# Layer-norm statistics: reordered tensor-engine sums, norm parts spread between weight tiles, later mean subtraction on the vector engine

A Trainium2 kernel in raw Bass, reviewed for correctness before it was run.

## The reference

~~~python
import math
import jax, jax.numpy as jnp
from jax import lax
import numpy as np
D_MODEL = 1024
BATCH = 1
SEQ = 512
DEPTH = 2
CHUNK = 64
N_MIXERS = 2
N_A = (DEPTH + 1) // 2
N_B = DEPTH // 2
N_HEADS_A = 16
HEAD_DIM_A = D_MODEL // N_HEADS_A
Q_BLOCK = 128
D_RNN = D_MODEL
N_BLOCKS_B = 8
BLOCK_B = D_RNN // N_BLOCKS_B
CONV_B = 4
LRU_C = 8.0
D_FF = 2816
CONV_F = 3
D_PLE = 256
LN_EPS = 1e-5
ALPHA = (2.0 * DEPTH) ** 0.25
BETA = (8.0 * DEPTH) ** -0.25
kernel_name = "fox_rglru_deepnorm_convffn_hybrid"
def layer_norm(x, g, b):
    xf = x.astype(jnp.float32)
    mu = jnp.mean(xf, axis=-1, keepdims=True)
    xc = xf - mu
    var = jnp.mean(xc * xc, axis=-1, keepdims=True)
    y = xc * lax.rsqrt(var + LN_EPS) * g.astype(jnp.float32) + b.astype(jnp.float32)
    return y.astype(x.dtype)
def causal_dwconv(x, w, b):
    k, c = w.shape
    y = lax.conv_general_dilated(
        x, w[:, None, :].astype(x.dtype), window_strides=(1,), padding=[(k - 1, 0)],
        dimension_numbers=("NWC", "WIO", "NWC"), feature_group_count=c)
    return y + b.astype(x.dtype)
def forgetting_attention(x, w_in, b_f, w_out):
    bsz, s, _ = x.shape
    h, dh = N_HEADS_A, HEAD_DIM_A
    proj = x @ w_in
    q, k, v, fg = jnp.split(proj, [D_MODEL, 2 * D_MODEL, 3 * D_MODEL], axis=-1)
    q = q.reshape(bsz, s, h, dh).transpose(0, 2, 1, 3)
    k = k.reshape(bsz, s, h, dh).transpose(0, 2, 1, 3)
    v = v.reshape(bsz, s, h, dh).transpose(0, 2, 1, 3)
    log_f = jax.nn.log_sigmoid((fg + b_f).astype(jnp.float32))
    c = jnp.cumsum(log_f, axis=1).transpose(0, 2, 1)
    n_blk = s // Q_BLOCK
    qb = q.reshape(bsz, h, n_blk, Q_BLOCK, dh).transpose(2, 0, 1, 3, 4)
    cb = c.reshape(bsz, h, n_blk, Q_BLOCK).transpose(2, 0, 1, 3)
    pos_k = jnp.arange(s)
    scale = 1.0 / math.sqrt(dh)
    def one_block(args):
        q_i, c_i, i = args
        logits = jnp.einsum("bhqd,bhkd->bhqk", q_i, k).astype(jnp.float32) * scale
        logits = logits + c_i[..., None] - c[:, :, None, :]
        pos_q = i * Q_BLOCK + jnp.arange(Q_BLOCK)
        mask = pos_k[None, :] <= pos_q[:, None]
        logits = jnp.where(mask, logits, -jnp.inf)
        probs = jax.nn.softmax(logits, axis=-1)
        return jnp.einsum("bhqk,bhkd->bhqd", probs.astype(v.dtype), v)
    o = lax.map(one_block, (qb, cb, jnp.arange(n_blk)))
    o = o.transpose(1, 0, 3, 2, 4).reshape(bsz, s, D_MODEL)
    return o @ w_out
def rglru_block(x, w_in, conv_w, conv_b, w_a, b_a, w_i, b_i, lam, w_out):
    bsz, s, _ = x.shape
    proj = x @ w_in
    xb, gb = jnp.split(proj, [D_RNN], axis=-1)
    xb = causal_dwconv(xb, conv_w, conv_b)
    xh = xb.reshape(bsz, s, N_BLOCKS_B, BLOCK_B)
    r = jax.nn.sigmoid(jnp.einsum("bsnc,ncd->bsnd", xh, w_a) + b_a).reshape(bsz, s, D_RNN)
    ig = jax.nn.sigmoid(jnp.einsum("bsnc,ncd->bsnd", xh, w_i) + b_i).reshape(bsz, s, D_RNN)
    log_a = -LRU_C * r.astype(jnp.float32) * jax.nn.softplus(-lam.astype(jnp.float32))
    a = jnp.exp(log_a)
    mult = jnp.sqrt(-jnp.expm1(2.0 * log_a))
    u = mult * (ig * xb).astype(jnp.float32)
    def combine(left, right):
        a1, b1 = left
        a2, b2 = right
        return a1 * a2, a2 * b1 + b2
    _, hseq = lax.associative_scan(combine, (a, u), axis=1)
    y = hseq.astype(x.dtype) * jax.nn.gelu(gb)
    return y @ w_out
def conv_ffn(x, w_up, conv_w, conv_b, w_down):
    hdn = x @ w_up
    hdn = causal_dwconv(hdn, conv_w, conv_b)
    val, gate = jnp.split(hdn, [D_FF], axis=-1)
    return (jax.nn.gelu(gate) * val) @ w_down
def setup_inputs(seed: int = 0) -> dict:
    key = jax.random.key(seed)
    ks = jax.random.split(key, 32)
    f32 = jnp.float32
    nrm = lambda k, shape, sc: jax.random.normal(k, shape, f32) * sc
    x = nrm(ks[0], (BATCH, SEQ, D_MODEL), 1.0)
    p = nrm(ks[1], (DEPTH, BATCH, SEQ, D_PLE), 1.0)
    col_scale = jnp.concatenate([
        jnp.ones((2 * D_MODEL,), f32),
        jnp.full((D_MODEL,), BETA, f32),
        jnp.full((N_HEADS_A,), 0.1, f32)])
    a_w_in = nrm(ks[2], (N_A, D_MODEL, 3 * D_MODEL + N_HEADS_A), D_MODEL ** -0.5) * col_scale
    a_b_f = jnp.linspace(1.0, 6.0, N_HEADS_A, dtype=f32)[None, :] + nrm(ks[3], (N_A, N_HEADS_A), 0.1)
    a_w_out = nrm(ks[4], (N_A, D_MODEL, D_MODEL), D_MODEL ** -0.5 * BETA)
    b_w_in = nrm(ks[5], (N_B, D_MODEL, 2 * D_RNN), D_MODEL ** -0.5)
    b_conv_w = nrm(ks[6], (N_B, CONV_B, D_RNN), CONV_B ** -0.5)
    b_conv_b = nrm(ks[7], (N_B, D_RNN), 0.02)
    b_w_a = nrm(ks[8], (N_B, N_BLOCKS_B, BLOCK_B, BLOCK_B), BLOCK_B ** -0.5)
    b_b_a = nrm(ks[9], (N_B, N_BLOCKS_B, BLOCK_B), 0.02)
    b_w_i = nrm(ks[10], (N_B, N_BLOCKS_B, BLOCK_B, BLOCK_B), BLOCK_B ** -0.5)
    b_b_i = nrm(ks[11], (N_B, N_BLOCKS_B, BLOCK_B), 0.02)
    a_pow_c = jax.random.uniform(ks[12], (N_B, D_RNN), f32, 0.9, 0.999)
    a_base = a_pow_c ** (1.0 / LRU_C)
    b_lam = jnp.log(a_base) - jnp.log1p(-a_base)
    b_w_out = nrm(ks[13], (N_B, D_RNN, D_MODEL), D_RNN ** -0.5 * BETA)
    f_w_up = nrm(ks[14], (DEPTH, D_MODEL, 2 * D_FF), D_MODEL ** -0.5)
    f_conv_w = nrm(ks[15], (DEPTH, CONV_F, 2 * D_FF), CONV_F ** -0.5)
    f_conv_b = nrm(ks[16], (DEPTH, 2 * D_FF), 0.02)
    f_w_down = nrm(ks[17], (DEPTH, D_FF, D_MODEL), D_FF ** -0.5 * BETA)
    ln1_g = 1.0 + nrm(ks[18], (DEPTH, D_MODEL), 0.02)
    ln1_b = nrm(ks[19], (DEPTH, D_MODEL), 0.02)
    ln2_g = 1.0 + nrm(ks[20], (DEPTH, D_MODEL), 0.02)
    ln2_b = nrm(ks[21], (DEPTH, D_MODEL), 0.02)
    ple_w = nrm(ks[22], (DEPTH, D_PLE, D_MODEL), D_PLE ** -0.5 * BETA)
    ple_gate_w = nrm(ks[23], (DEPTH, D_MODEL, D_MODEL), D_MODEL ** -0.5)
    ple_gate_b = nrm(ks[24], (DEPTH, D_MODEL), 0.02)
    return {"x": x, "p": p,
            "a_w_in": a_w_in, "a_b_f": a_b_f, "a_w_out": a_w_out,
            "b_w_in": b_w_in, "b_conv_w": b_conv_w, "b_conv_b": b_conv_b,
            "b_w_a": b_w_a, "b_b_a": b_b_a, "b_w_i": b_w_i, "b_b_i": b_b_i,
            "b_lam": b_lam, "b_w_out": b_w_out,
            "f_w_up": f_w_up, "f_conv_w": f_conv_w, "f_conv_b": f_conv_b, "f_w_down": f_w_down,
            "ln1_g": ln1_g, "ln1_b": ln1_b, "ln2_g": ln2_g, "ln2_b": ln2_b,
            "ple_w": ple_w, "ple_gate_w": ple_gate_w, "ple_gate_b": ple_gate_b}
def reference(x, p, a_w_in, a_b_f, a_w_out,
              b_w_in, b_conv_w, b_conv_b, b_w_a, b_b_a, b_w_i, b_b_i, b_lam, b_w_out,
              f_w_up, f_conv_w, f_conv_b, f_w_down,
              ln1_g, ln1_b, ln2_g, ln2_b,
              ple_w, ple_gate_w, ple_gate_b):
    for i in range(DEPTH):
        j = i // N_MIXERS
        if i % N_MIXERS == 0:
            m = forgetting_attention(x, a_w_in[j], a_b_f[j], a_w_out[j])
        else:
            m = rglru_block(x, b_w_in[j], b_conv_w[j], b_conv_b[j], b_w_a[j], b_b_a[j],
                            b_w_i[j], b_b_i[j], b_lam[j], b_w_out[j])
        x = layer_norm(ALPHA * x + m, ln1_g[i], ln1_b[i])
        ff = conv_ffn(x, f_w_up[i], f_conv_w[i], f_conv_b[i], f_w_down[i])
        x = layer_norm(ALPHA * x + ff, ln2_g[i], ln2_b[i])
        gate = jax.nn.sigmoid(x @ ple_gate_w[i] + ple_gate_b[i])
        x = x + gate * (p[i] @ ple_w[i])
    return x
_drawn_inputs = setup_inputs
def setup_inputs(seed=0):
    import zlib
    import numpy as np
    out = dict(_drawn_inputs(seed))
    spreads = {}
    factors = {'b_conv_b': 2.724, 'b_b_a': 64.0, 'b_b_i': 52.981, 'f_conv_b': 6.27, 'ple_gate_b': 8.0}
    for name, (base, spread) in spreads.items():
        noise = np.random.default_rng([zlib.crc32(name.encode()), seed]).standard_normal(out[name].shape)
        drawn = base * np.exp(spread * noise) if base else spread * noise
        out[name] = __import__('jax').numpy.asarray(drawn.astype(out[name].dtype))
    for name, factor in factors.items():
        out[name] = (out[name] * factor).astype(out[name].dtype)
    return out
~~~

## The kernel before

This version passed the check below.

Parts that the change does not touch are left out, as marked.

~~~python
from contextlib import ExitStack
import concourse.bass as bass
from concourse import mybir
F32 = mybir.dt.float32
F32R = mybir.dt.float32r
BF16 = mybir.dt.bfloat16
ALU = mybir.AluOpType
ACT = mybir.ActivationFunctionType
AX_X = mybir.AxisListType.X
P = 128
SEQ = 512
D_MODEL = 1024
DEPTH = 2
HEADS = 16
HEAD_DIM = D_MODEL // HEADS
D_FF = 2816
D_PLE = 256
CONV_F = 3
CONV_B = 4
LN_EPS = 1e-5
ALPHA = (2.0 * DEPTH) ** 0.25
KT = D_MODEL // P
FT = D_FF // P
PAIRS = HEADS // 2
QT = SEQ // P
UNIT = KT * P
TOGETHER = 5
OUT_TOGETHER = (5, 7)
SHIFT_TILES = 3
SLOTS = 4
TURN_AT = 2
FIRST_AT = (1, 1, 4, 5, 6)
SECOND_AT = (0, 0, 2, 3, 4)
PARTS_AT = 5
PLE_AT = (0, 1, 3)
MASKED = -3.0e38
LOG1P_TERMS = [1.0 / (2 * n + 1) for n in range(9)]
COLS = {}
def _columns():
    at = 0
    for layer in range(DEPTH):
        for name, n in (("ln1_g", KT), ("ln1_b", KT), ("ln2_g", KT), ("ln2_b", KT), ("gate_b", KT),
                        ("conv", 2 * FT * (CONV_F + 1))):
            COLS[name, layer] = at
            at += n
    for name, n in (("rg_conv", KT * (CONV_B + 1)), ("rg_ba", KT), ("rg_bi", KT), ("rg_lam", KT)):
        COLS[name] = at
        at += n
    return at
N_COLS = _columns()
class Phase:
    def __init__(self, slots, iters, widths, first, filled, lead):
        self.slots, self.iters, self.widths, self.first, self.filled, self.lead = (
            slots, iters, widths, first, filled, lead)
    def unit(self, i, r):
        return i * len(self.slots) + (self.first + r)
    def fills(self, i, r):
        s = self.slots[r]
        return i * self.slots.count(s) + (self.filled[s] + self.slots[:r + 1].count(s))
    def slot_free(self, i, r):
        return i * len(self.slots) + (self.first + r + 1 + SLOTS - self.lead[r])
    def done(self, i, r):
        return i * len(self.slots) + (self.first + r + 1 + SLOTS)
def plan():
    whole = [UNIT]
    down = [8 * P, 7 * P, 7 * P]
    want = [("qkv", [0, 1, 2], PAIRS, whole), ("out0", [0, 1, 2, 3], 2, whole),
            ("up0", [0, 1, 2, 3], 2 * FT // 4, whole), ("down0", [0, 1, 2] * 2, KT // 2, down),
            ("ple0", [0, 1], 1, whole), ("gate0", [2, 3, 0, 1], 2, whole),
            ("rg", [2, 3, 0, 1], 2 * KT // 4, whole), ("out1", [2, 3, 0, 1], 2, whole),
            ("up1", [2, 3, 0, 1], 2 * FT // 4, whole), ("down1", [2, 3, 0] * 2, KT // 2, down),
            ("ple1", [2, 3], 1, whole), ("gate1", [0, 1, 2, 3], 2, whole)]
    phases, first, last, filled = {}, 0, [-SLOTS] * SLOTS, [0] * SLOTS
# ... lines 74 to 85 left out
def hybrid_trunk_kernel(nc, xT, pT, w_square, w_down, w_forget, b_forget, w_lru, columns, outT):
    phases = plan()
    with ExitStack() as ctx:
        def sem(name):
            return ctx.enter_context(nc.semaphore(name))
        start = (nc.sbuf_base + 63) // 64 * 64
        size = 207 * 1024
        ctx.enter_context(nc.sbuf_tensor("arena", [P, size // 4], F32))
        at = [start]
        def place(name, shape, dt, where=None):
            n = 4 if dt != BF16 else 2
            for k in shape[1:]:
# ... lines 98 to 170 left out
        banks = [ctx.enter_context(nc.psum_tensor(f"bank{n}", [P, SEQ], F32)) for n in range(8)]
        c_dram = nc.dram_tensor("forget_rows", (HEADS, SEQ), F32, kind="Internal").ap()
# ... lines 173 to 245 left out
        def _(pool):
# ... lines 247 to 249 left out
            pool.memset(mean_of[:], 1.0 / D_MODEL)
            pool.memset(less_shift[:], -1.0 / P)
            pool.memset(ident[:], 1.0)
            pool.memset(ident_bf[:], 1.0)
# ... lines 254 to 264 left out
            for ph in phases.values():
                with pool.Fori(0, ph.iters) as i:
                    for r, s in enumerate(ph.slots):
# ... lines 268 to 271 left out
                        pool.drain()
                        pool.tensor_scalar(w_hi[:, s, 0:w], stage[:, s, 0:w], 1.0, 0.0, ALU.mult, ALU.add)
                        pool.drain()
                        pool.tensor_tensor(w_lo[:, s, 0:w], stage[:, s, 0:w], w_hi[:, s, 0:w].bitcast(F32),
                                           ALU.subtract).then_inc(unit_split, 1)
        @block.tensor
        def _(pe):
            pe.sem_inc(unit_used, SLOTS)
            def unit_ready(ph, i, r):
                pe.wait_ge(unit_split, ph.done(i, r))
            def three(out, s, c, m_hi, m_lo, first, last):
                pe.matmul(out, w_hi[:, s, c:c + P], m_hi, start=first, stop=False)
                pe.matmul(out, w_hi[:, s, c:c + P], m_lo, start=False, stop=False)
                return pe.matmul(out, w_lo[:, s, c:c + P], m_hi, start=False, stop=last)
            def whole_tile(ph, i, r, bank, hi, lo, beside={}):
                unit_ready(ph, i, r)
                for k in range(KT):
                    if k - 1 in beside:
                        beside[k - 1]()
                    mm = three(banks[bank][:], ph.slots[r], k * P, hi[:, k, :], lo[:, k, :], k == 0, k == KT - 1)
                mm.then_inc(unit_used, 1)
            def norm_shift(n):
                pe.wait_ge(part_sum, n + 1)
                pe.matmul(banks[6][:], shift_of[:], part_total[:], start=True, stop=True).then_inc(shift_done, 1)
            def token_sums(c, src, weights, start, stop):
                for t in range(QT):
                    mm = pe.matmul(banks[6][:, c + t:c + t + 1], src[:, t * P:(t + 1) * P], weights,
                                   start=start and t == 0, stop=stop, skip_group_check=True)
                return mm
            def norm_parts(n):
                pe.wait_ge(parts_ready, n + 1)
                pe.matmul(banks[7][:], mean_of[:], total[:], start=True, stop=False)
                token_sums(0, shift, less_shift[:], True, False)
                token_sums(0, total, mean_of[:, 0:1], False, False)
                token_sums(QT, squares, mean_of[:, 0:1], False, False)
            def norm_mean(n):
                pe.wait_ge(sum_ready, n + 1)
                pe.matmul(banks[7][:], mean_of[:], x[:, KT - 1, :], start=False, stop=True).then_inc(mean_done, 1)
                token_sums(0, x[:, KT - 1, :], mean_of[:, 0:1], False, True)
            def norm_square(n):
                pe.wait_ge(square_done, (n + 1) * KT)
                token_sums(QT, dist[:, (KT - 1) % 2, :], mean_of[:, 0:1], False, True).then_inc(var_done, 1)
            def norm_spread(n):
                for t in range(QT):
                    pe.wait_ge(diag_ready, n * QT + t + 1)
                    mm = pe.matmul(banks[6][:, t * P:(t + 1) * P], mean_of[:], dist[:, 0, t * P:(t + 1) * P],
                                   start=True, stop=True, skip_group_check=True)
                mm.then_inc(spread_done, 1)
            pe.wait_ge(inputs_loaded, 64)
            pe.wait_ge(consts_set, 1)
            for k in range(KT):
                mm = pe.matmul(banks[0][0:HEADS, :], wf[:, k, :], x[:, k, :], start=(k == 0), stop=(k == KT - 1))
            mm.then_inc(fg_done, 1)
            qkv = phases["qkv"]
            S_AT = [(3, 384), (4, 0), (3, 0), (2, 0)]
            def project(j, r, bank, beside={}):
                whole_tile(qkv, j, r, bank, x_hi, x_lo, beside)
            def scores(j, h):
                pe.wait_ge(exp_ready, j * 8 + (h * 4))
                if h == 0:
                    pe.wait_ge(q_read, j + 1)
                    pe.wait_ge(kv_read, j * 2 + 2)
                    pe.wait_ge(row_loaded, j * 16 + 16)
                for t in (3, 2, 0, 1):
                    bank, c = S_AT[t]
                    w = (t + 1) * P
                    pe.matmul(banks[bank][:, c:c + w], q_ext[0:HEAD_DIM + 1, h, t * P:(t + 1) * P],
                              k_ext[0:HEAD_DIM + 1, h, 0:w], start=True, stop=False, skip_group_check=True)
                    mm = pe.matmul(banks[bank][:, c + w - P:c + w], ident_bf[:], mask_bf[:], start=False,
                                   stop=True, skip_group_check=True)
                mm.then_inc(s_done, 1)
            PT_AT = [(5, 0), (6, 0), (5, 0), (5, 256)]
            def turn_probs(j, h, step):
                if step == 0:
                    pe.wait_ge(probs_ready, j * 2 + (h + 1))
                pe.wait_ge(pt_read, j * 6 + (h * 3 + max(step, 1)))
                for kt in ((0,), (1,), (2, 3))[step]:
                    bank, c = PT_AT[kt]
                    for t in range(kt, QT):
                        a0 = (t * (t + 1) // 2 + kt) * P
                        mm = pe.transpose(banks[bank][:, c + (t - kt) * P:c + (t - kt + 1) * P],
                                          probs[:, h, a0:a0 + P], ident[:])
                mm.then_inc(pt_done, 1)
            def sum_values(j, h, tiles):
                if h == 0 and tiles[0] == 0:
                    pe.wait_ge(vt_read, j + 1)
                for kt in tiles:
                    w, c0 = (QT - kt) * P, sum(QT - t for t in range(kt)) * P
                    pe.wait_ge(pt_read, j * 6 + (h * 3 + min(kt, 2) + 2))
                    mm = pe.matmul(banks[7][h * HEAD_DIM:(h + 1) * HEAD_DIM, kt * P:SEQ],
                                   v_tok[:, kt, h * HEAD_DIM:(h + 1) * HEAD_DIM], probs_t[:, c0:c0 + w],
                                   start=(kt == 0), stop=(kt == QT - 1), skip_group_check=True)
                if tiles[-1] == QT - 1:
                    mm.then_inc(pv_done, 1)
            def turn_values(j):
                pe.wait_ge(kv_read, j * 2 + 2)
                pe.wait_ge(o_read, j + 1)
                for t in range(QT):
                    mm = pe.transpose(banks[7][:, t * P:(t + 1) * P], v_chan[:, t * P:(t + 1) * P], ident[:])
                mm.then_inc(vt_done, 1)
# ... lines 372 to 385 left out
            with pe.Fori(1, PAIRS) as j:
                scores(j - 1, 0)
                pe.wait_ge(kv_read, j * 2)
                project(j, 0, 0, {TURN_AT: lambda: turn_values(j - 1)})
                scores(j - 1, 1)
                project(j, 1, 1, head(j - 1, 0, FIRST_AT))
                pe.wait_ge(q_read, j + 1)
                project(j, 2, 0, head(j - 1, 1, SECOND_AT))
            EARLY_OUT = [(k, r) for r in range(3) for k in range(KT - 1)]
            def early_out(r, beside):
                unit_ready(phases["out0"], 0, r)
                for k, _ in EARLY_OUT[:KT - 1]:
                    if r == 0:
                        pe.wait_ge(mix_lo_ready, k + 1)
                    three(banks[r][:], phases["out0"].slots[r], k * P, mix_hi[:, k, :], mix_lo[:, k, :],
                          k == 0, False)
                    if k in beside:
                        beside[k]()
            scores(PAIRS - 1, 0)
            pe.wait_ge(kv_read, PAIRS * 2)
            early_out(0, {TURN_AT: lambda: turn_values(PAIRS - 1)})
            scores(PAIRS - 1, 1)
            early_out(1, head(PAIRS - 1, 0, FIRST_AT))
            pe.wait_ge(exp_ready, PAIRS * 8)
            early_out(2, head(PAIRS - 1, 1, SECOND_AT))
            def square_phase(name, hi, lo, ready, count, together, between=None, bank_free=None, started=(),
                             beside_last={}):
                ph = phases[name]
                for r in range(4):
                    unit_ready(ph, 0, r)
                    pe.wait_ge(tile_read[name], r + 1)
                steps = [(k, r) for k in range(together) for r in range(4)]
                steps += [(k, r) for r in range(4) for k in range(together, KT)]
                steps = [step for step in steps if step not in started]
                waited = set()
                for k, r in steps:
                    if k == 0 and bank_free is not None:
                        bank_free(r)
                    if k not in waited:
                        waited.add(k)
                        pe.wait_ge(ready, count + k + 1)
                    mm = three(banks[r][:], ph.slots[r], k * P, hi[:, k, :], lo[:, k, :], k == 0, k == KT - 1)
                    if k == KT - 1:
                        mm.then_inc(unit_used, 1)
                if between is not None:
                    between()
                with pe.Fori(1, ph.iters) as i:
                    for r in range(4):
                        pe.wait_ge(tile_read[name], i * 4 + (r + 1))
                        whole_tile(ph, i, r, r, hi, lo, beside_last if r == 3 else {})
            def down_tile(name, layer, i, half, beside=None):
                ph = phases[name]
                pe.wait_ge(tile_read[name], i * 2 + (half + 1))
                k = 0
                for part in range(3):
                    r = half * 3 + part
                    unit_ready(ph, i, r)
                    for c in range(ph.widths[r] // P):
                        if k >= FT - 4:
                            pe.wait_ge(h_lo_ready, layer * FT + 2 + k + 1)
                        mm = three(banks[half][:], ph.slots[r], c * P, h_hi[:, k, :], h_lo[:, k, :],
                                   k == 0, k == FT - 1)
                        k += 1
                    mm.then_inc(unit_used, 1)
                    if part == 1 and beside is not None:
                        beside()
            def down_rounds(name, layer, a, b):
                with pe.Fori(a, b) as i:
                    for half in range(2):
                        down_tile(name, layer, i, half)
            def ple_tiles(name, layer, a, b):
                ph = phases[name]
                for m in range(a, b):
                    r, c = m // 4, m % 4
                    if c == 0:
                        unit_ready(ph, 0, r)
                    pe.wait_ge(p_lo_ready, (layer + 1) * 2)
                    if m >= 4:
                        pe.wait_ge(tile_read[name], m - 3)
                    for k in range(2):
                        mm = three(banks[2 + m % 4][:], ph.slots[r], (c * 2 + k) * P, p_hi[:, k, :], p_lo[:, k, :],
                                   k == 0, k == 1)
                    mm.then_inc(emb_done, 1)
                    if c == 3:
                        pe.wait_ge(emb_done, layer * KT + m + 1)
                        pe.sem_inc(unit_used, 1)
                if b == KT:
                    pe.wait_ge(tile_read[name], KT - 2)
            def rest_of_layer(layer):
                square_phase(f"out{layer}", mix_hi, mix_lo, mix_lo_ready, layer * KT,
                             OUT_TOGETHER[layer], lambda: norm_shift(2 * layer), rg_bank_free if layer else None, () if layer else EARLY_OUT,
                             {PARTS_AT: lambda: norm_parts(2 * layer)})
                norm_mean(2 * layer)
                norm_square(2 * layer)
                norm_spread(2 * layer)
                square_phase(f"up{layer}", x_hi, x_lo, x_lo_ready, (layer * 3 + 1) * KT, TOGETHER)
                pe.wait_ge(tile_read[f"up{layer}"], 4 + 2 * FT - 2)
                down_rounds(f"down{layer}", layer, 0, KT // 4)
                norm_shift(2 * layer + 1)
                down_rounds(f"down{layer}", layer, KT // 4, KT // 2 - 1)
                down_tile(f"down{layer}", layer, KT // 2 - 1, 0)
                down_tile(f"down{layer}", layer, KT // 2 - 1, 1, lambda: norm_parts(2 * layer + 1))
                ple_tiles(f"ple{layer}", layer, 0, PLE_AT[0])
                norm_mean(2 * layer + 1)
                ple_tiles(f"ple{layer}", layer, PLE_AT[0], PLE_AT[1])
                norm_square(2 * layer + 1)
                ple_tiles(f"ple{layer}", layer, PLE_AT[1], PLE_AT[2])
                norm_spread(2 * layer + 1)
                ple_tiles(f"ple{layer}", layer, PLE_AT[2], KT)
                square_phase(f"gate{layer}", x_hi, x_lo, x_lo_ready, (layer * 3 + 2) * KT, TOGETHER)
            def rg_bank_free(r):
                pe.wait_ge((rg_x_read, rg_g_read)[r // 2], KT + 1 + r % 2)
            rest_of_layer(0)
            rg = phases["rg"]
            pe.sem_inc(rg_gates, 2)
            def rg_gate_products(i, half):
                pe.wait_ge(rg_conv, i * 2 + (half + 1))
                pe.wait_ge(lru_w_loaded[half], (i + 1) * 16)
                pe.wait_ge(rg_sig, i * 2 + (half + 1))
                pe.matmul(banks[4 + half * 2][:], w_ai[:, half, 0:P], conv_x[:, half, :], start=True, stop=True)
                pe.matmul(banks[5 + half * 2][:], w_ai[:, half, P:2 * P], conv_x[:, half, :], start=True,
                          stop=True).then_inc(rg_gates, 1)
            def rg_round(i, first):
                for r in range(4):
                    if first:
                        pe.wait_ge(tile_read["gate0"], 4 + KT - 3 + r)
                    if r == 0 and first:
                        pe.wait_ge(x_lo_ready, 3 * KT + 1)
                    pe.wait_ge((rg_x_read, rg_g_read)[r // 2], i * 2 + (r % 2 + 1))
                    whole_tile(rg, i, r, r, next_hi, next_lo,
                               {k: (lambda k=k: pe.wait_ge(x_lo_ready, 3 * KT + k + 2)) for k in range(KT - 1)}
                               if first and r == 0 else {})
                    if r == 2:
                        rg_gate_products(i, 0)
                        rg_gate_products(i, 1)
            rg_round(0, True)
            with pe.Fori(1, rg.iters) as i:
                rg_round(i, False)
            rest_of_layer(1)
        @block.vector
        def _(dve):
            def log1p_twice(q, e, den, q2, acc):
                dve.tensor_scalar(den, e, 2.0, None, ALU.add)
                dve.drain()
                dve.reciprocal(q2, den)
                dve.drain()
                dve.tensor_tensor(q, e, q2, ALU.mult)
                dve.drain()
                dve.tensor_tensor(q2, q, q, ALU.mult)
                dve.drain()
                dve.tensor_scalar(acc, q2, LOG1P_TERMS[-1], None, ALU.mult)
                dve.drain()
                for c in LOG1P_TERMS[-2:0:-1]:
                    dve.scalar_tensor_tensor(acc, acc, c, q2, ALU.add, ALU.mult)
                    dve.drain()
                dve.scalar_tensor_tensor(acc, acc, LOG1P_TERMS[0], q, ALU.add, ALU.mult)
                dve.drain()
            def norm_tile(n, m):
                xm = x[:, m, :]
                dve.tensor_tensor(dist[:, m % 2, :], xm, shift[:], ALU.subtract).then_inc(dist_ready, 1)
            def layer_norm(n, layer, g):
                dve.wait_ge(mean_done, n + 1)
                dve.tensor_tensor(x[:, 0, :], x[:, 0, :], banks[7][:], ALU.subtract)
                dve.wait_ge(var_done, n + 1)
                dve.tensor_copy(norm_stat[:, 0:QT], banks[6][:, 0:QT])
                dve.drain()
                dve.tensor_tensor(norm_stat[:, 0:QT], banks[6][:, 0:QT], norm_stat[:, 0:QT], ALU.mult)
                dve.drain()
                dve.tensor_tensor(norm_stat[:, QT:2 * QT], banks[6][:, QT:2 * QT], norm_stat[:, 0:QT],
                                  ALU.subtract).then_inc(var_ready, 1)
                dve.wait_ge(dev_ready, n + 1)
                dve.reciprocal(norm_stat[:, 0:QT], norm_stat[:, QT:2 * QT])
                dve.drain()
                for t in range(QT):
                    dve.tensor_scalar(dist[:, 0, t * P:(t + 1) * P], ident[:], norm_stat[:, t:t + 1],
                                      float(D_MODEL), ALU.mult, ALU.mult).then_inc(diag_ready, 1)
                dve.wait_ge(spread_done, n + 1)
                for m in range(KT + 1):
                    if m < KT:
                        c = COLS[g, layer] + m
                        dve.scalar_tensor_tensor(x[:, m, :], x[:, m, :], cols[:, c:c + 1], banks[6][:],
                                                 ALU.mult, ALU.mult).then_inc(scaled, 1)
                    if m < KT - 1:
                        dve.tensor_tensor(x[:, m + 1, :], x[:, m + 1, :], banks[7][:], ALU.subtract)
                    if m > 0:
                        dve.wait_ge(x_hi_ready, (x_round[0] * KT) + m)
                        dve.tensor_tensor(x_lo[:, m - 1, :], x[:, m - 1, :], x_hi[:, m - 1, :].bitcast(F32),
                                          ALU.subtract).then_inc(x_lo_ready, 1)
                    dve.drain()
                x_round[0] += 1
            x_round = [0]
            def residual_phase(name, n, per_round, units):
                ph = phases[name]
                def residual(i, r, add_from, add_to):
                    dve.wait_ge(unit_used, ph.done(i, (r + 1) * units - 1))
                    xm = x[:, bass.ds(i * per_round + r, 1), :].rearrange("p a n -> p (a n)") \
                        if not isinstance(i, int) else x[:, i * per_round + r, :]
                    dve.scalar_tensor_tensor(xm, xm, ALPHA, banks[r][:], ALU.mult,
                                             ALU.add).then_inc(tile_read[name], 1)
                    dve.drain()
                    if add_from is not None:
                        dve.tensor_tensor(add_to, add_from, xm, ALU.add)
                def add_square(m, first):
                    dve.wait_ge(square_done, n * KT + m + 1)
                    if first:
                        dve.tensor_copy(squares[:], dist[:, 0, :])
                    else:
                        dve.tensor_tensor(squares[:], squares[:], dist[:, m % 2, :], ALU.add)
                    dve.drain()
                tiles = [(m // per_round, m % per_round) for m in range(KT)]
                residual(*tiles[0], None, None)
                residual(*tiles[1], x[:, 0, :], part_total[:])
                residual(*tiles[2], part_total[:], part_total[:])
                dve.drain()
                dve.sem_inc(part_sum, 1)
                residual(*tiles[3], part_total[:], total[:])
                dve.wait_ge(shift_ready, n + 1)
                for m in range(KT):
                    if m == KT - 1:
                        add_square(m - 1, False)
                        dve.sem_inc(parts_ready, 1)
                        residual(*tiles[m], None, None)
                        dve.sem_inc(sum_ready, 1)
                    elif m >= 4:
                        residual(*tiles[m], total[:], total[:])
                    norm_tile(n, m)
                    if 0 < m < KT - 1:
                        add_square(m - 1, m == 1)
            dve.wait_ge(inputs_loaded, 64)
            for m in range(KT):
                dve.wait_ge(x_hi_ready, m + 1)
                dve.tensor_tensor(x_lo[:, m, :], x[:, m, :], x_hi[:, m, :].bitcast(F32),
                                  ALU.subtract).then_inc(x_lo_ready, 1)
            x_round[0] = 1
            dve.wait_ge(fg_done, 1)
# ... lines 621 to 684 left out
            def conv_ffn(layer):
                name = f"up{layer}"
                base = COLS["conv", layer]
                with dve.Fori(0, FT // 2) as i:
                    for half in range(2):
                        for part in (1, 0):
                            r = half * 2 + part
                            c = (i * 4 + r) * (CONV_F + 1) + base
                            t = tmp[:, r, :]
                            dve.wait_ge(conv_first, layer * 2 * FT + i * 4 + (half * 2 + (2 - part)))
                            dve.scalar_tensor_tensor(t[:, 1:SEQ], banks[r][:, 0:SEQ - 1], cols[:, bass.ds(c + 1, 1)],
                                                     t[:, 1:SEQ], ALU.mult, ALU.add)
                            dve.drain()
                            dve.scalar_tensor_tensor(t[:, 2:SEQ], banks[r][:, 0:SEQ - 2], cols[:, bass.ds(c, 1)],
                                                     t[:, 2:SEQ], ALU.mult, ALU.add).then_inc(conv_done, 1)
                            dve.wait_ge(conv_done, layer * 2 * FT + i * 4 + (half * 2 + (2 - part)))
                        dve.sem_inc(tile_read[name], 2)
                        n = layer * FT + i * 2 + (half + 1)
# ... lines 703 to 710 left out
            def embed(layer):
                for k in range(2):
                    dve.wait_ge(p_hi_ready, layer * 2 + k + 1)
                    dve.tensor_tensor(p_lo[:, k, :], p_in[:, k, :], p_hi[:, k, :].bitcast(F32),
                                      ALU.subtract).then_inc(p_lo_ready, 1)
            def gate(layer):
                last = layer == DEPTH - 1
                with dve.Fori(0, 2) as i:
                    for r in range(4):
# ... lines 720 to 727 left out
                        if not last:
                            for m in next_tiles(r):
                                dve.wait_ge(x_hi_ready, i * 4 + (x_round[0] * KT + m + 1))
                                dve.tensor_tensor(one(next_lo, i * 4 + m), one(x, i * 4 + m),
                                                  one(next_hi, i * 4 + m).bitcast(F32),
                                                  ALU.subtract).then_inc(x_lo_ready, 1)
                x_round[0] += not last
            def rest_of_layer(layer):
# ... lines 736 to 755 left out
            dve.drain()
            dve.tensor_scalar(lz, lam4[:, 5, :], -2.0, None, ALU.mult).then_inc(lam_abs, 1)
            dve.sem_inc(h_lo_ready, 2)
            dve.sem_inc(emb_added, 4)
# ... lines 760 to 788 left out
            def rg_low(i, half):
                dve.wait_ge(mix_hi_ready, i * 2 + (half + 1 + KT))
                m = i * 2 + half
                dve.tensor_tensor(one(mix_lo, m), state[:, half, :], one(mix_hi, m).bitcast(F32),
                                  ALU.subtract).then_inc(mix_lo_ready, 1)
            with dve.Fori(0, KT // 2) as i:
                for step in (rg_convolve, rg_input, rg_scan, rg_output, rg_low):
# ... lines 796 to 799 left out
        def _(act):
            x_round = [0]
            def norm_squares(n):
                act.wait_ge(shift_done, n + 1)
                act.copy(shift[:], banks[6][:]).then_inc(shift_ready, 1)
                for m in range(KT):
                    act.wait_ge(dist_ready, n * KT + m + 1)
                    act.activation(dist[:, m % 2, :], dist[:, m % 2, :], ACT.Square).then_inc(square_done, 1)
            def layer_norm(n, layer, b, beside=None):
                act.wait_ge(var_ready, n + 1)
                act.activation(norm_stat[:, QT:2 * QT], norm_stat[:, QT:2 * QT], ACT.Sqrt,
# ... lines 811 to 845 left out
            def exponentials(j, h, weighed):
                if weighed:
                    act.wait_ge(pt_done, j * 6 - (3 - h * 3))
                for n, (t, (bank, c)) in enumerate(((3, (2, 0)), (2, (3, 0)), (0, (3, 384)), (1, (4, 0)))):
                    act.wait_ge(max_ready, j * 8 + (h * 4 + max(n + 1, 3 if n in (1, 2) else 0)))
                    a0, w = t * (t + 1) // 2 * P, (t + 1) * P
                    act.activation(probs[:, h, a0:a0 + w], banks[bank][:, c:c + w], ACT.Exp,
# ... lines 853 to 855 left out
            def turned_probs(j, h, weighed):
                for step, (bank, a0, w) in enumerate(((5, 0, 512), (6, 512, 384), (5, 896, 384))):
                    act.wait_ge(pt_done, j * 6 + (h * 3 + step + 1))
                    if step == 0 and weighed:
                        act.wait_ge(pv_done, j * 2 + h)
# ... lines 861 to 883 left out
            def conv_ffn(layer):
                name = f"up{layer}"
                base = COLS["conv", layer]
                with act.Fori(0, FT // 2) as i:
                    for half in range(2):
                        act.wait_ge(unit_used, phases[name].done(i, half * 2 + 1))
                        act.wait_ge(h_lo_ready, i * 2 + (layer * FT + half + 1))
                        for part in (1, 0):
                            r = half * 2 + part
                            c = (i * 4 + r) * (CONV_F + 1) + base
                            act.activation(tmp[:, r, :], banks[r][:], ACT.Identity, bias=cols[:, bass.ds(c + 3, 1)],
# ... lines 895 to 901 left out
            def embedding_input(layer):
# ... lines 903 to 906 left out
                for k in range(2):
                    act.copy(p_hi[:, k, :], p_in[:, k, :]).then_inc(p_hi_ready, 1)
            def embedding(layer, a, b):
                for m in range(a, b):
                    act.wait_ge(emb_done, layer * KT + m + 1)
                    act.copy(emb[:, m, :], banks[2 + m % 4][:]).then_inc(tile_read[f"ple{layer}"], 1)
            def gate(layer):
                name = f"gate{layer}"
                with act.Fori(0, 2) as i:
                    for r in range(4):
                        act.wait_ge(unit_used, phases[name].done(i, r))
                        act.wait_ge(emb_added, i * 4 + (layer * KT + r + 1))
                        act.activation(tmp[:, r, :], banks[r][:], ACT.Sigmoid,
                                       bias=cols[:, bass.ds(i * 4 + (COLS["gate_b", layer] + r), 1)])\
                            .then_inc(gated, 1)
                        act.drain()
                        act.sem_inc(tile_read[name], 1)
                        if layer < DEPTH - 1:
                            for m in next_tiles(r):
                                act.wait_ge(emb_added, i * 4 + (4 + layer * KT + m + 1))
                                act.copy(one(next_hi, i * 4 + m), one(x, i * 4 + m)).then_inc(x_hi_ready, 1)
            def rest_of_layer(layer):
                norm_squares(2 * layer)
                layer_norm(2 * layer, layer, "ln1_b")
                conv_ffn(layer)
                embedding_input(layer)
                norm_squares(2 * layer + 1)
                embedding(layer, 0, PLE_AT[2])
                act.sem_inc(tile_read[f"gate{layer}"], 4)
                layer_norm(2 * layer + 1, layer, "ln2_b",
                           lambda m: embedding(layer, KT // 2 + m if m else PLE_AT[2], KT // 2 + m + 1))
                gate(layer)
            act.wait_ge(lam_abs, 1)
            act.activation(lam4[:, 1, :], lam4[:, 1, :], ACT.Exp, scale=-1.0).then_inc(lam_exp, 1)
            rest_of_layer(0)
            act.wait_ge(lam_abs, 2)
            act.sem_inc(rg_sig, 2)
            act.sem_inc(rg_g_read, 2)
            rg = phases["rg"]
            def col(c):
                return cols[:, c:c + 1] if isinstance(c, int) else cols[:, bass.ds(c, 1)]
            def rg_blocks(i, reused):
                if reused:
                    act.wait_ge(rg_y, i * 2)
                for half in range(2):
                    c = (i * 2 + half) * (CONV_B + 1) + COLS["rg_conv"]
                    act.wait_ge(unit_used, rg.done(i, half))
                    act.activation(conv_x[:, half, :], banks[half][:], ACT.Identity, bias=col(c + CONV_B),
                                   scale=col(c + (CONV_B - 1))).then_inc(rg_first, 1)
                for half in range(2):
                    m = i * 2 + half
                    act.wait_ge(rg_gates, m + 3)
# ... lines 959 to 964 left out
                for half in range(2):
                    at = bass.ds(i * 2 + half, 1) if not isinstance(i, int) else slice(half, half + 1)
                    act.activation(decay[:, half, :], gate_r[:, half, :], ACT.Exp, scale=lam4[:, 0, at])
                    act.activation(half_t[:, half, :], gate_r[:, half, :], ACT.Tanh, scale=lam4[:, 5, at])
# ... lines 969 to 976 left out
                for half in range(2):
                    act.wait_ge(rg_y, i * 2 + (half + 1))
                    act.copy(one(mix_hi, i * 2 + half), state[:, half, :]).then_inc(mix_hi_ready, 1)
            rg_blocks(0, False)
            with act.Fori(1, rg.iters) as i:
                rg_blocks(i, True)
            rest_of_layer(1)
def _tiles(w):
# ... lines 985 to 988 left out
def kernel(**inputs):
# ... lines 990 to 1029 left out
    ins = [nc.dram_tensor(n, a.shape, F32, kind="ExternalInput").ap() for n, a in arrays.items()]
    out = nc.dram_tensor("outT", (KT, P, SEQ), F32, kind="ExternalOutput").ap()
# ... lines 1032 to 1035 left out
~~~

## The change

The change shortens the stretch between the last residual tile of a norm and the normalised output. The partial sums of `norm_parts` are split into three steps and slotted between contraction steps of the last weight tile. The token sums that feed the variance run before the full mean matmul. The vector engine starts on the variance at once and subtracts the mean from tile 0 while the tensor engine spreads the inverse deviation. `PLE_AT` shrinks to two split points, and `keep_warm` adds optional filler matmuls, with all counts at zero.

~~~diff
--- before.py
+++ after.py
@@ -30,10 +30,11 @@
 SLOTS = 4
 TURN_AT = 2
 FIRST_AT = (1, 1, 4, 5, 6)
 SECOND_AT = (0, 0, 2, 3, 4)
-PARTS_AT = 5
-PLE_AT = (0, 1, 3)
+PARTS_AT = 4
+PLE_AT = (1, 3)
+WARM = (0, 0, 0)
 MASKED = -3.0e38
 LOG1P_TERMS = [1.0 / (2 * n + 1) for n in range(9)]
 COLS = {}
 def _columns():
@@ -297,27 +298,33 @@
                 for t in range(QT):
                     mm = pe.matmul(banks[6][:, c + t:c + t + 1], src[:, t * P:(t + 1) * P], weights,
                                    start=start and t == 0, stop=stop, skip_group_check=True)
                 return mm
-            def norm_parts(n):
-                pe.wait_ge(parts_ready, n + 1)
-                pe.matmul(banks[7][:], mean_of[:], total[:], start=True, stop=False)
-                token_sums(0, shift, less_shift[:], True, False)
-                token_sums(0, total, mean_of[:, 0:1], False, False)
-                token_sums(QT, squares, mean_of[:, 0:1], False, False)
-            def norm_mean(n):
+            def norm_parts(n, step):
+                if step == 0:
+                    pe.wait_ge(parts_ready, n + 1)
+                    pe.matmul(banks[7][:], mean_of[:], total[:], start=True, stop=False)
+                    token_sums(0, shift, less_shift[:], True, False)
+                if step == 1:
+                    token_sums(0, total, mean_of[:, 0:1], False, False)
+                if step == 2:
+                    token_sums(QT, squares, mean_of[:, 0:1], False, False)
+            def norm_sums(n):
                 pe.wait_ge(sum_ready, n + 1)
-                pe.matmul(banks[7][:], mean_of[:], x[:, KT - 1, :], start=False, stop=True).then_inc(mean_done, 1)
                 token_sums(0, x[:, KT - 1, :], mean_of[:, 0:1], False, True)
-            def norm_square(n):
+                keep_warm(WARM[0])
                 pe.wait_ge(square_done, (n + 1) * KT)
                 token_sums(QT, dist[:, (KT - 1) % 2, :], mean_of[:, 0:1], False, True).then_inc(var_done, 1)
+                pe.matmul(banks[7][:], mean_of[:], x[:, KT - 1, :], start=False, stop=True).then_inc(mean_done, 1)
             def norm_spread(n):
                 for t in range(QT):
                     pe.wait_ge(diag_ready, n * QT + t + 1)
                     mm = pe.matmul(banks[6][:, t * P:(t + 1) * P], mean_of[:], dist[:, 0, t * P:(t + 1) * P],
                                    start=True, stop=True, skip_group_check=True)
                 mm.then_inc(spread_done, 1)
+            def keep_warm(count):
+                for _ in range(count):
+                    pe.matmul(banks[5][:], w_hi[:, 0, 0:P], mix_hi[:, 0, :], start=True, stop=True)
             pe.wait_ge(inputs_loaded, 64)
             pe.wait_ge(consts_set, 1)
             for k in range(KT):
                 mm = pe.matmul(banks[0][0:HEADS, :], wf[:, k, :], x[:, k, :], start=(k == 0), stop=(k == KT - 1))
@@ -432,9 +439,9 @@
                 with pe.Fori(1, ph.iters) as i:
                     for r in range(4):
                         pe.wait_ge(tile_read[name], i * 4 + (r + 1))
                         whole_tile(ph, i, r, r, hi, lo, beside_last if r == 3 else {})
-            def down_tile(name, layer, i, half, beside=None):
+            def down_tile(name, layer, i, half, beside={}):
                 ph = phases[name]
                 pe.wait_ge(tile_read[name], i * 2 + (half + 1))
                 k = 0
                 for part in range(3):
@@ -442,14 +449,14 @@
                     unit_ready(ph, i, r)
                     for c in range(ph.widths[r] // P):
                         if k >= FT - 4:
                             pe.wait_ge(h_lo_ready, layer * FT + 2 + k + 1)
+                        if k - 1 in beside:
+                            beside[k - 1]()
                         mm = three(banks[half][:], ph.slots[r], c * P, h_hi[:, k, :], h_lo[:, k, :],
                                    k == 0, k == FT - 1)
                         k += 1
                     mm.then_inc(unit_used, 1)
-                    if part == 1 and beside is not None:
-                        beside()
             def down_rounds(name, layer, a, b):
                 with pe.Fori(a, b) as i:
                     for half in range(2):
                         down_tile(name, layer, i, half)
@@ -473,26 +480,26 @@
                     pe.wait_ge(tile_read[name], KT - 2)
             def rest_of_layer(layer):
                 square_phase(f"out{layer}", mix_hi, mix_lo, mix_lo_ready, layer * KT,
                              OUT_TOGETHER[layer], lambda: norm_shift(2 * layer), rg_bank_free if layer else None, () if layer else EARLY_OUT,
-                             {PARTS_AT: lambda: norm_parts(2 * layer)})
-                norm_mean(2 * layer)
-                norm_square(2 * layer)
+                             {PARTS_AT + step: (lambda step=step: norm_parts(2 * layer, step)) for step in range(3)})
+                norm_sums(2 * layer)
+                keep_warm(WARM[1])
                 norm_spread(2 * layer)
+                keep_warm(WARM[2])
                 square_phase(f"up{layer}", x_hi, x_lo, x_lo_ready, (layer * 3 + 1) * KT, TOGETHER)
                 pe.wait_ge(tile_read[f"up{layer}"], 4 + 2 * FT - 2)
                 down_rounds(f"down{layer}", layer, 0, KT // 4)
                 norm_shift(2 * layer + 1)
                 down_rounds(f"down{layer}", layer, KT // 4, KT // 2 - 1)
                 down_tile(f"down{layer}", layer, KT // 2 - 1, 0)
-                down_tile(f"down{layer}", layer, KT // 2 - 1, 1, lambda: norm_parts(2 * layer + 1))
+                down_tile(f"down{layer}", layer, KT // 2 - 1, 1,
+                          {2 * KT - 4 + 2 * step: (lambda step=step: norm_parts(2 * layer + 1, step)) for step in range(3)})
                 ple_tiles(f"ple{layer}", layer, 0, PLE_AT[0])
-                norm_mean(2 * layer + 1)
+                norm_sums(2 * layer + 1)
                 ple_tiles(f"ple{layer}", layer, PLE_AT[0], PLE_AT[1])
-                norm_square(2 * layer + 1)
-                ple_tiles(f"ple{layer}", layer, PLE_AT[1], PLE_AT[2])
                 norm_spread(2 * layer + 1)
-                ple_tiles(f"ple{layer}", layer, PLE_AT[2], KT)
+                ple_tiles(f"ple{layer}", layer, PLE_AT[1], KT)
                 square_phase(f"gate{layer}", x_hi, x_lo, x_lo_ready, (layer * 3 + 2) * KT, TOGETHER)
             def rg_bank_free(r):
                 pe.wait_ge((rg_x_read, rg_g_read)[r // 2], KT + 1 + r % 2)
             rest_of_layer(0)
@@ -543,10 +550,8 @@
             def norm_tile(n, m):
                 xm = x[:, m, :]
                 dve.tensor_tensor(dist[:, m % 2, :], xm, shift[:], ALU.subtract).then_inc(dist_ready, 1)
             def layer_norm(n, layer, g):
-                dve.wait_ge(mean_done, n + 1)
-                dve.tensor_tensor(x[:, 0, :], x[:, 0, :], banks[7][:], ALU.subtract)
                 dve.wait_ge(var_done, n + 1)
                 dve.tensor_copy(norm_stat[:, 0:QT], banks[6][:, 0:QT])
                 dve.drain()
                 dve.tensor_tensor(norm_stat[:, 0:QT], banks[6][:, 0:QT], norm_stat[:, 0:QT], ALU.mult)
@@ -558,8 +563,10 @@
                 dve.drain()
                 for t in range(QT):
                     dve.tensor_scalar(dist[:, 0, t * P:(t + 1) * P], ident[:], norm_stat[:, t:t + 1],
                                       float(D_MODEL), ALU.mult, ALU.mult).then_inc(diag_ready, 1)
+                dve.wait_ge(mean_done, n + 1)
+                dve.tensor_tensor(x[:, 0, :], x[:, 0, :], banks[7][:], ALU.subtract)
                 dve.wait_ge(spread_done, n + 1)
                 for m in range(KT + 1):
                     if m < KT:
                         c = COLS[g, layer] + m
@@ -930,12 +937,12 @@
                 layer_norm(2 * layer, layer, "ln1_b")
                 conv_ffn(layer)
                 embedding_input(layer)
                 norm_squares(2 * layer + 1)
-                embedding(layer, 0, PLE_AT[2])
+                embedding(layer, 0, PLE_AT[1])
                 act.sem_inc(tile_read[f"gate{layer}"], 4)
                 layer_norm(2 * layer + 1, layer, "ln2_b",
-                           lambda m: embedding(layer, KT // 2 + m if m else PLE_AT[2], KT // 2 + m + 1))
+                           lambda m: embedding(layer, KT // 2 + m if m else PLE_AT[1], KT // 2 + m + 1))
                 gate(layer)
             act.wait_ge(lam_abs, 1)
             act.activation(lam4[:, 1, :], lam4[:, 1, :], ACT.Exp, scale=-1.0).then_inc(lam_exp, 1)
             rest_of_layer(0)
~~~

## The check

The check is the build for the chip, then a run in the instruction-level simulator with its race detector on. The run must end, and the outputs must be finite and agree with the reference within bounds. The ways it can end:

A. it passes
B. a data race: two accesses to the same memory (SBUF, PSUM or DRAM) that nothing orders, a PSUM bank conflict among them
C. a semaphore race: a wait that different increments can meet, or an increment or clear that is not ordered with a wait and can change what the wait sees
D. deadlock or hang: instructions wait on each other for ever, whether the build finds the cycle, the simulator stops, or the run times out
E. NaN or inf turns up in an output or on the way
F. wrong values: finite, but they differ from the reference by more than the check allows
G. a read of memory that was never written or still holds another tile's data, or an access out of bounds
H. the build refuses the kernel: no space, an operand or instruction that the hardware rules do not allow, or a check of the builder such as low-precision accumulation
I. the chip stops the program with an error

## The review, before the run

**Split parts.** In `whole_tile` the keys are 4, 5, 6, so the steps run before k = 5, 6, 7, and all three are reached with `KT` = 8. In `down_tile` the keys are 12, 14, 16, so they run before k = 13, 15, 17 of 22. Step 0 waits on `parts_ready`. The vector engine raises it after tile 6 and its square, neither of which needs tile 7, so there is no cycle. The late reads of `total` and `squares` are safe: `residual` for tile 7 waits for that tile's last unit, and it writes neither buffer.

**Bank 6.** Only the first matmul of `token_sums(0, shift, ..., True, False)` has start set. It clears the bits of the whole bank, so columns 1 to 7 overwrite first and then accumulate. The order of the sums is unchanged. `var_done` sits on the last token sum, and PE matmuls finish in order. `norm_spread` rewrites bank 6 only after `diag_ready`, by which time the vector engine has read the statistics.

**Bank 7.** The group opens in step 0 and closes with the `x[:, KT - 1, :]` matmul, which raises `mean_done`. The vector engine reads the bank only after that wait. `norm_spread` may run meanwhile, but in bank 6. `x[:, 7, :]` is changed only inside the loop, after `mean_done`.

**PLE tiles.** The order is now tile 0, `norm_sums`, tiles 1 and 2, `norm_spread`, tiles 3 to 7. ACT takes `embedding(layer, 0, 3)` before its norm. Those three tiles precede `norm_spread`, so `dev_ready` and `diag_ready` can follow. Tile 0 reaches bank 2 earlier than before, but the `h_lo_ready` waits in the down tiles already cover the last convolution reads. The embedding range still starts at 3, as with the old `PLE_AT[2]`.

**Semaphores.** `mean_done`, `var_done`, `sum_ready` and `parts_ready` each still rise once per norm, against waits on n + 1. `keep_warm(0)` emits nothing, so bank 5 is untouched.

**Least trusted place: tile 0 in the vector engine's `layer_norm`.** The old code subtracted the mean from `x[:, 0, :]` first, and several `dve.drain()` lines followed before the loop. The new order is:

- `dve.tensor_tensor(x[:, 0, :], x[:, 0, :], banks[7][:], ALU.subtract)`
- `dve.wait_ge(spread_done, n + 1)`
- at m = 0, `dve.scalar_tensor_tensor(x[:, m, :], x[:, m, :], ...)`

The third line reads and rewrites all 512 columns that the first line writes. There is no drain between them, and the subtraction raises no semaphore.

The `spread_done` wait does not help. It descends from PE's `norm_spread`, which waits on `diag_ready`. The fourth `diag_ready` increment belongs to an instruction issued before the subtraction. PE may therefore have finished the spread while the subtraction is still in flight.

The Trainium skill's VectorE page says that program order does not protect a same-engine read after write without a semaphore or something between. The rest of this kernel follows that rule. For m = 1 to 7 the subtraction and the scaling are separated by the `dve.drain()` at the end of each trip, and `residual` drains before it reads `xm` again. Only the m = 0 pair has lost its separation, in all four norms. A `dve.drain()` after the subtraction would close it.

If the simulator executes the two instructions in order, the numbers would still be right. The race detector should report the pair at the first norm. Nothing earlier in the changed code looks faulty.

A 9%, B 84%, C 1%, D 2%, E 0.5%, F 2%, G 0.5%, H 0.5%, I 0.5%.

Forecast: B

## The result

The version failed with a data race.

~~~text
RaceCondition: Single-core race (core 0)
READ(x_49) without proper synchronization with prior op WRITE(x_49) which is DVE instruction #251, but this READ is only synchronized with DVE instructions through #250.
Prior Instruction I-4836 : DVE TensorTensor wait:S[mean_done]>=1 out=[dt.float32@x_49_set:[[4096, 128], [1, 512]]] in=[dt.float32@x_49_set:[[4096, 128], [1, 512]], dt.float32@bank7_set:[[512, 128], [1, 512]]] op=AluOpType.subtract 
Current Instruction I-4838 : DVE TensorScalarPtr wait:S[spread_done]>=1 out=[dt.float32@x_49_set:[[4096, 128], [1, 512]]] in=[dt.float32@x_49_set:[[4096, 128], [1, 512]], dt.float32@cols_55_set:[[496, 128], [1, 1]], dt.float32@bank6_set:[[512, 128], [1, 512]]] op0=AluOpType.mult reverse0=False op1=AluOpType.mult reverse1=False apply_transpose=False is_tensor_scalar_addr=False is_scalar_tensor_tensor=True is_tensor_tensor_scan=False negate_second_output=False  update:S[scaled]++1
~~~

## The repair

A later version passed the same check. Against the failing version:

~~~diff
--- before.py
+++ after.py
@@ -317,19 +317,19 @@
                 pe.matmul(banks[7][:], mean_of[:], x[:, KT - 1, :], start=False, stop=True).then_inc(mean_done, 1)
             def norm_spread(n):
                 for t in range(QT):
                     pe.wait_ge(diag_ready, n * QT + t + 1)
                     mm = pe.matmul(banks[6][:, t * P:(t + 1) * P], mean_of[:], dist[:, 0, t * P:(t + 1) * P],
                                    start=True, stop=True, skip_group_check=True)
                 mm.then_inc(spread_done, 1)
             def keep_warm(count):
                 for _ in range(count):
-                    pe.matmul(banks[5][:], w_hi[:, 0, 0:P], mix_hi[:, 0, :], start=True, stop=True)
+                    pe.matmul(banks[5][:], mix_hi[:, 0, 0:P], mix_hi[:, 0, :], start=True, stop=True)
             pe.wait_ge(inputs_loaded, 64)
             pe.wait_ge(consts_set, 1)
             for k in range(KT):
                 mm = pe.matmul(banks[0][0:HEADS, :], wf[:, k, :], x[:, k, :], start=(k == 0), stop=(k == KT - 1))
             mm.then_inc(fg_done, 1)
             qkv = phases["qkv"]
             S_AT = [(3, 384), (4, 0), (3, 0), (2, 0)]
             def project(j, r, bank, beside={}):
                 whole_tile(qkv, j, r, bank, x_hi, x_lo, beside)
@@ -560,18 +560,19 @@
                                   ALU.subtract).then_inc(var_ready, 1)
                 dve.wait_ge(dev_ready, n + 1)
                 dve.reciprocal(norm_stat[:, 0:QT], norm_stat[:, QT:2 * QT])
                 dve.drain()
                 for t in range(QT):
                     dve.tensor_scalar(dist[:, 0, t * P:(t + 1) * P], ident[:], norm_stat[:, t:t + 1],
                                       float(D_MODEL), ALU.mult, ALU.mult).then_inc(diag_ready, 1)
                 dve.wait_ge(mean_done, n + 1)
                 dve.tensor_tensor(x[:, 0, :], x[:, 0, :], banks[7][:], ALU.subtract)
+                dve.drain()
                 dve.wait_ge(spread_done, n + 1)
                 for m in range(KT + 1):
                     if m < KT:
                         c = COLS[g, layer] + m
                         dve.scalar_tensor_tensor(x[:, m, :], x[:, m, :], cols[:, c:c + 1], banks[6][:],
                                                  ALU.mult, ALU.mult).then_inc(scaled, 1)
                     if m < KT - 1:
                         dve.tensor_tensor(x[:, m + 1, :], x[:, m + 1, :], banks[7][:], ALU.subtract)
                     if m > 0:
~~~

## Which parts matter

Each of these was run through the same check:

- only the part of the repair at lines 326 to 326 (from `pe.matmul(banks[5][:], w_hi[:, 0, 0:P], mix_hi[:, 0, :], start=True, s`) of the failing version: failed with a data race, as before
- only the part of the repair at lines 569 to 569 (from `dve.wait_ge(spread_done, n + 1)`) of the failing version: passed the check

## Why

The fault is in the vector engine's `layer_norm`, at tile 0. After the change, three lines follow each other:

- `dve.tensor_tensor(x[:, 0, :], x[:, 0, :], banks[7][:], ALU.subtract)`
- `dve.wait_ge(spread_done, n + 1)`
- at m = 0, `dve.scalar_tensor_tensor(x[:, m, :], x[:, m, :], cols[:, c:c + 1], banks[6][:],`

The third line reads the 512 columns that the first has just written. No `dve.drain()` stands between them, and the subtraction carries no `then_inc` that a later wait could use.

The wait on `spread_done` looks like a separator but orders something else. Tensor raises `spread_done` at the end of `norm_spread`. Each matmul there waits on `diag_ready`, and the vector engine raises the last `diag_ready` from the fourth `tensor_scalar`, just before the subtraction in code order. The chain therefore proves that the diagonals are finished and says nothing of the instruction after them.

The tool's message fits this. The write is a `TensorTensor` with `wait:S[mean_done]>=1`, subtracting `bank7`. The read is a `TensorScalarPtr` with `wait:S[spread_done]>=1`. Both name `x_49` with no offset and 512 columns, which is tile 0, and both waits have value 1, so this is n = 0, the first norm. The read is "only synchronized with DVE instructions through #250", while the write is #251. By code order #250 would be the last `tensor_scalar`; the message does not name it.

The earlier version did the same subtraction first. The statistics steps that follow it contain several `dve.drain()` lines, so tile 0 was finished long before the loop. Moving the line past them, and past the last instruction that raises `diag_ready`, left nothing that orders it before the read. Tiles 1 to 7 kept theirs: each is subtracted in trip m − 1, and the `dve.drain()` at the end of that trip precedes its scaling.

The repair's `dve.drain()` directly after the subtraction removes the race. With only that line the check passes. It is a cure and does not merely quiet the detector: the Trainium skill's page "PSUM — Partial Sum Buffer" says that a drain waits until the engine is fully idle, so the subtraction has completed before the scaling is issued. The line is inside the shared function, so it covers every norm.

The change in `keep_warm`, from `w_hi[:, 0, 0:P]` to `mix_hi[:, 0, 0:P]`, has nothing to do with this failure. Alone it fails with the same race. `WARM = (0, 0, 0)` makes the loop run zero times, so neither form emits an instruction here. What the old operand would do with non-zero counts is not run.

The run stopped at the first report, so the same pair in later norms was never reported in its own right. That the whole check passes with the drain alone shows that the reordered sums, the split `norm_parts` and the new `PLE_AT` needed no repair under it. Whether the failing version would have produced correct numbers with the detector off is not run.

## On a chip

Possibly. The Trainium skill's page "VectorE: DVE Perf Modes" reports stale same-engine reads without a semaphore on trn2, in cases such as the tail of a tile just written. A full-tile read in the same column order, behind a wait that may already be met, is not among those measurements, so harm for this exact pair is not shown.

## The review in hindsight

The review was right in letter and place. The deciding step was following `spread_done` backwards instead of accepting it as a barrier: "The fourth `diag_ready` increment belongs to an instruction issued before the subtraction." That predicts the message's gap of one instruction between write and synchronised point.

Comparing with the old code, where the drains stood between the two lines, and with the per-trip drain for tiles 1 to 7, narrowed the fault to the m = 0 pair. The review named the repair that passed on its own, and it placed the first report in the first norm, as the tool did. It also dismissed `keep_warm` correctly, because its counts are zero. No real flaw shows against the run.

## What to carry to other kernels

When an instruction moves later in one engine's stream, list the drains and waits it leaves behind, and check that something still separates it from the next instruction that reads its output. A wait on another engine's semaphore, where the increment sits on a compute instruction (as `spread_done` does on the last matmul), covers that engine's compute work up to the increment and what that work had waited for in turn, and need not cover this engine's latest instruction: trace it back to the increment on this engine and see whether the moved instruction comes before or after that. Same-engine program order is not enough for a read after write on the vector engine.
